# A change to a kernel

A Trainium2 kernel in raw Bass for eight cores. Each change is traced through the code before it is run; then its result is given, and at the end why.

## The inputs

From the reference program:

~~~python
D_MODEL = 1024
BATCH = 8
SEQ = 4096
DEPTH = 1
DA_HEADS = 4
DA_HEAD_DIM = 64
DA_V_DIM = 2 * DA_HEAD_DIM
DA_WIDTH = DA_HEADS * DA_V_DIM
QK_WIDTH = DA_HEADS * 2 * DA_HEAD_DIM
FT_GROUPS = 4
FT_GROUP_DIM = 128
FT_WIDTH = FT_GROUPS * FT_GROUP_DIM
MIX_WIDTH = DA_WIDTH + FT_WIDTH
IN_PROJ_WIDTH = 2 * QK_WIDTH + DA_WIDTH + FT_WIDTH
D_FF = 2816
CONV_WIDTH = 3
Q_BLOCK = 128
EPS = 1e-6
SUBLN_EPS = 1e-5
def setup_inputs(seed: int = 0) -> dict:
    key = jax.random.key(seed)
    ks = jax.random.split(key, 16)
    f32 = jnp.float32
    nrm = lambda k, shape, s: (jax.random.normal(k, shape, f32) * s)
    return {
        "x": jax.random.normal(ks[0], (BATCH, SEQ, D_MODEL), f32),
        "g_mix": 1.0 + nrm(ks[1], (DEPTH, D_MODEL), 0.02),
        "w_in": nrm(ks[2], (DEPTH, D_MODEL, IN_PROJ_WIDTH), D_MODEL ** -0.5),
        "lambda_q1": nrm(ks[3], (DEPTH, DA_HEAD_DIM), 0.1),
        "lambda_k1": nrm(ks[4], (DEPTH, DA_HEAD_DIM), 0.1),
        "lambda_q2": nrm(ks[5], (DEPTH, DA_HEAD_DIM), 0.1),
        "lambda_k2": nrm(ks[6], (DEPTH, DA_HEAD_DIM), 0.1),
        "g_subln": 1.0 + nrm(ks[7], (DEPTH, DA_V_DIM), 0.02),
        "w_ft": nrm(ks[8], (DEPTH, FT_GROUPS, FT_GROUP_DIM, FT_GROUP_DIM), FT_GROUP_DIM ** -0.5),
        "w_out": nrm(ks[9], (DEPTH, MIX_WIDTH, D_MODEL), MIX_WIDTH ** -0.5),
        "g_ffn": 1.0 + nrm(ks[10], (DEPTH, D_MODEL), 0.02),
        "w_up": nrm(ks[11], (DEPTH, D_MODEL, 2 * D_FF), D_MODEL ** -0.5),
        "w_conv": nrm(ks[12], (DEPTH, CONV_WIDTH, 2 * D_FF), CONV_WIDTH ** -0.5),
        "b_conv": nrm(ks[13], (DEPTH, 2 * D_FF), 0.01),
        "w_down": nrm(ks[14], (DEPTH, D_FF, D_MODEL), D_FF ** -0.5),
        "g_final": 1.0 + nrm(ks[15], (D_MODEL,), 0.02),
    }
~~~

## The kernel

This version passes the check below. Parts that the changes do not touch are left out, as marked.

~~~python
import math
from contextlib import ExitStack
import numpy as np
import concourse.bass as bass
import concourse.mybir as mybir
from concourse.bass_utils import run_bass_kernel_spmd
F32 = mybir.dt.float32
BF16 = mybir.dt.bfloat16
F16 = mybir.dt.float16
I32 = mybir.dt.int32
AF = mybir.ActivationFunctionType
ALU = mybir.AluOpType
AX = mybir.AxisListType
S_LEN = 4096
D = 1024
NT = S_LEN // 128
KC = D // 128
NH = 4
DFF = 2816
NCH = DFF // 128
EPS = 1e-6
SUBLN_EPS = 1e-5
LAMBDA_INIT = 0.8 - 0.6 * math.exp(0.0)
SLOPES = [2.0 ** (-8.0 * (h + 1) / NH) for h in range(NH)]
PI_IN = 3.1415925
FT_NORM = 1.0 / math.sqrt(4096.0 * 128.0)
def build_program():
    nc = bass.Bass("TRN2", target_bir_lowering=False, dynamic_dma_scratch_size=8192)
    def dr(n, shp, dt=F32, kind="ExternalInput"):
        return nc.dram_tensor(n, shp, dt, kind=kind).ap()
# ... lines 31 to 44 left out
    wup_s = nc.dram_tensor("wup_s", [NCH, 128, 2 * KC * 128], BF16).ap()
    wdn_s = nc.dram_tensor("wdn_s", [DFF, D], BF16).ap()
    wout_s = nc.dram_tensor("wout_s", [D, D], BF16).ap()
    y_s = nc.dram_tensor("y_s", [64, 128, 512], BF16).ap()
    SB0 = (nc.sbuf_base + 31) // 32 * 32
    MIX_O, CON_O, QT_O, KT_O, R_O = 0, 65536, 67584, 100352, 133120
    def at(name, shape, dt, off):
        return nc.alloc_sbuf_tensor_at(name, shape, dt, offset=SB0 + off)
    with ExitStack() as st:
        def sem(name):
            return st.enter_context(nc.semaphore(name))
# ... lines 56 to 61 left out
        ssF = at("ssF", [128, 8], F32, CON_O + 1536)
        ssE = at("ssE", [128, 4], F32, CON_O + 1568)
        ssq = at("ssqA", [128, 4], F32, CON_O + 1600)
        rden = at("rden", [128, 8], F32, CON_O + 1632)
        ssb = at("ssb", [128, 4], F32, CON_O + 1664)
        R2f = at("R2f", [128, 4], F32, CON_O + 1696)
        fpm = at("fpm", [128, NH, 2, 4], F32, CON_O + 1728)
        T2 = at("T2", [128, 64], BF16, CON_O + 1856)
        R2 = at("R2", [128, 4], I32, CON_O + 1984)
        win_sb = mixT[:, 0:4, :].rearrange("p a (b n) -> p (a b) n", n=2048)
        QT = at("QT", [128, NH, S_LEN], BF16, QT_O)
        KT = at("KT", [128, NH, S_LEN], BF16, KT_O)
        VA = at("VA", [128, NT, NH, 129], BF16, R_O)
        colb = at("colb", [128, NH, 60], F32, R_O + 33024)
        Bt = at("Bt", [128, NH, 2, 256], F16, R_O + 33984)
        ident16 = at("ident16", [128, 128], F16, R_O + 38080)
        G = at("G", [128, 4, 256], BF16, R_O + 38336)
        Qp = at("Qp", [128, 2, 2, 512], BF16, R_O + 73152)
        X_O, H_O, E_O = R_O + 40384, R_O + 56768, R_O + 77248
        NX = 3
# ... lines 82 to 101 left out
        WC = at("WC", [128, 256], F32, QT_O + 2 * 8192 + 7168)
# ... lines 103 to 105 left out
        PH = [at("PH%d" % i, [128, 8, 128], I32, X_O + 4096 * i) for i in range(4)]
        MB = at("MB", [128, 64, 128], BF16, H_O)
        Oul = at("Oul", [128, 3, 3, 387], F32, X_O)
        Zb = [at("Zb0", [128, 512], BF16, X_O + 13952), at("Zb1", [128, 512], BF16, E_O + 8192)]
# ... lines 110 to 112 left out
        Y2 = [at("Y2_%d" % i, [128, 8, 512], BF16, KT_O + 8192 * i) for i in range(3)]
# ... lines 114 to 124 left out
        pt = st.enter_context(nc.psum_tensor("pt", [128, 1024], BF16))
        pa = st.enter_context(nc.psum_tensor("pa", [128, 1024], F32))
        pb = st.enter_context(nc.psum_tensor("pb", [128, 1024], F32))
        pc = st.enter_context(nc.psum_tensor("pc", [128, 1536], F32))
        N_CONST = 5 * 16
        SC128 = 2.0 * PI_IN / 128.0
        SC64 = 2.0 * PI_IN / 64.0
        SC4096 = 2.0 * PI_IN / 4096.0
        s_wupc, s_wdnc, s_woutc, s_wcv = sem("w_upcast"), sem("w_dncast"), sem("w_outcast"), sem("w_conv")
        s_wd, s_wo, s_gffn, s_gfin = sem("w_dn"), sem("w_out"), sem("w_gffn"), sem("w_gfin")
        s_proj, s_evA, s_evD, s_vev, s_xnA = sem("a_proj"), sem("a_evA"), sem("a_evD"), sem("a_vev"), sem("a_xn")
        s_phs, s_ph, s_MB, s_G = sem("d_phs"), sem("d_ph"), sem("d_MB"), sem("d_G")
        s_qz, s_qp, s_qk, s_exp = sem("b_qz"), sem("b_qp"), sem("b_qk"), sem("b_exp")
        s_ptf, s_pte = sem("b_ptf"), sem("b_pte")
        s_yst = [sem("d_yst%d" % i) for i in range(2)]
        s_y2 = [sem("d_y2_%d" % i) for i in range(3)]
        def evicted(n):
            sp, oi = divmod(n, 12)
            if on_scalar(oi):
                return s_evA, 4 * sp + oi // 2 + 1
            return s_evD, 8 * sp + (oi // 2 + 1 if oi < 8 else oi - 8 + 5)
        def on_scalar(oi):
            return oi < 8 and oi % 2 == 0
        NSP = NT // 4
        s_iota0, s_iotaB, s_iotaF, s_const, s_lam, s_lame = sem("a_iota"), sem("a_iotaB"), sem("a_iotaF"), sem("a_const"), sem("a_lam"), sem("a_lame")
        s_pre, s_prep, s_sin, s_wfs, s_gm2 = sem("a_pre"), sem("a_prep"), sem("a_sin"), sem("a_wfs"), sem("a_gm2")
        def phases(e, c):
            if c == 0:
                e.wait_ge(s_xnA, NT)
            if c >= 4:
                e.wait_ge(s_MB, c - 3)
            for i in range(8):
                e.scalar_tensor_tensor(out=PH[c % 4][:, i, :], in0=kp[:], scalar=row[:, 8 * c + i:8 * c + i + 1], in1=offt[:], op0=ALU.mult, op1=ALU.add).then_inc(s_phs, 1)
            e.wait_ge(s_phs, 8 * (c + 1))
            e.tensor_single_scalar(out=PH[c % 4][:], in_=PH[c % 4][:], scalar=4095, op=ALU.bitwise_and).then_inc(s_ph, 1)
        def sines(e, c):
            e.wait_ge(s_ph, c + 1)
            e.activation(out=MB[:, 8 * c:8 * c + 8, :], in_=PH[c % 4][:], func=AF.Sin, scale=SC4096, bias=nbias[:, 0:1]).then_inc(s_MB, 1)
        def projection():
            s_x = [sem("a_x%d" % i) for i in range(NX)]
# ... lines 165 to 170 left out
                def load_x(t):
                    if t >= NX:
                        e.wait_ge(s_xnA, t - NX + 1)
                    e.dma_start(out=xt[t % NX][:], in_=x_d[t * 128:(t + 1) * 128, :]).then_inc(s_x[t % NX], 16)
# ... lines 175 to 185 left out
            def a_pool(e):
# ... lines 187 to 210 left out
                for n in range(2):
                    e.wait_ge(*evicted(12 * n))
                    for c in range(2):
                        rows = slice(c * 64, c * 64 + 64)
                        e.tensor_copy(out=Qp[rows, n, c, :], in_=QT[rows, 0, n * 512:(n + 1) * 512]).then_inc(s_qp, 1)
                e.wait_ge(s_xnA, NT)
                e.dma_start(out=wout_s[:, :], in_=wout_d[:, :]).then_inc(s_woutc, 16)
                for c in range(2):
                    e.dma_start(out=wdn_s[c * (DFF // 2):(c + 1) * (DFF // 2), :], in_=wdn_d[c * (DFF // 2):(c + 1) * (DFF // 2), :]).then_inc(s_wdnc, 16)
            def a_tensor(e):
                e.wait_ge(s_ident, 1)
                for sp in range(NSP + 1):
                    for tt in range(4):
                        t = sp * 4 + tt
                        if sp < NSP:
# ... lines 226 to 228 left out
                            for kc in range(KC):
                                ins = e.transpose(pt[:, kc * 128:(kc + 1) * 128], xn[t % 2][:, kc * 128:(kc + 1) * 128], ident[:])
                            ins.then_inc(s_tr, 1)
                        if sp > 0:
                            hs = (sp - 1) % 2
                            for oi in range(tt * 3, tt * 3 + 3):
# ... lines 235 to 243 left out
                                for kc in range(KC):
                                    ins = e.matmul(pc[:, bank * 512:(bank + 1) * 512], lhsT=win_sb[:, kc, col0:col0 + 128], rhs=hT[hs][:, kc, :], start=(kc == 0), stop=(kc == KC - 1))
                                ins.then_inc(s_proj, 1)
                        if t == 28:
                            e.wait_ge(s_sin, 2)
                            e.wait_ge(s_wfs, 32)
                            for g in range(4):
                                pg = pa if g < 2 else pb
                                for ri in range(2):
                                    c0 = 512 + g % 2 * 256 + ri * 128
                                    ins = e.matmul(pg[:, c0:c0 + 128], lhsT=WC[:, ri * 128:(ri + 1) * 128], rhs=wfs[g // 2][:, g % 2, :], start=True, stop=True)
                            ins.then_inc(s_gm2, 1)
                        if sp < NSP:
                            pv = pa if t % 2 == 0 else pb
# ... lines 258 to 262 left out
                            for kc in range(KC):
                                ins = e.matmul(pv[:, 0:512], lhsT=hT[sp % 2][:, kc, tt * 128:(tt + 1) * 128], rhs=win_sb[:, kc, 1024:1536], start=(kc == 0), stop=(kc == KC - 1))
                            ins.then_inc(s_v, 1)
            def a_scalar(e):
                def statistics(t):
                    c = t % 4
                    e.wait_ge(s_x[t % NX], 16 * (t // NX + 1))
                    if t >= 4:
                        e.wait_ge(s_xnA, t - 3)
                    if t >= 2:
                        e.wait_ge(s_tr, t - 1)
                    e.activation(out=xn[t % 2][:], in_=xt[t % NX][:], func=AF.Square, accum_out=ssq[:, c:c + 1]).then_inc(s_sq, 1)
                    e.wait_ge(s_var, t + 1)
                    e.activation(out=ssq[:, c:c + 1], in_=ssq[:, c:c + 1], func=AF.Ln).then_inc(s_ln, 1)
                    e.wait_ge(s_ln, t + 1)
                    e.activation(out=ssq[:, c:c + 1], in_=ssq[:, c:c + 1], func=AF.Exp, scale=-0.5).then_inc(s_rstd, 1)
                statistics(0)
                for sp in range(NSP + 1):
                    for tt in range(4):
# ... lines 282 to 284 left out
                        if t == 20:
                            e.wait_ge(s_lam, 4)
                            e.activation(out=lams[:, 2:4], in_=lams[:, 0:2], func=AF.Exp).then_inc(s_lame, 1)
                        if t == 26:
                            e.wait_ge(s_prep, 18)
                            for half in range(2):
                                e.activation(out=WC[:, half * 128:(half + 1) * 128], in_=ci2[:, half, :], func=AF.Sin, scale=SC128, bias=nbias[:, 0:1]).then_inc(s_sin, 1)
                            e.activation(out=T2[:], in_=t2_i[:], func=AF.Sin, scale=SC64, bias=nbias[:, 0:1]).then_inc(s_sin, 1)
                        if t == 21:
                            e.wait_ge(s_pre, 1)
# ... lines 295 to 297 left out
                        if sp < NSP:
                            e.wait_ge(s_tr, t + 1)
                            if tt == 0 and sp >= 2:
                                e.wait_ge(s_proj, 12 * (sp - 1))
                            e.activation(out=hT[sp % 2][:, :, tt * 128:(tt + 1) * 128], in_=pt[:].rearrange("p (k n) -> p k n", k=KC), func=AF.Copy).then_inc(s_hT, 1)
                        if sp > 0:
                            for oi in range(tt * 3, tt * 3 + 3):
                                n = (sp - 1) * 12 + oi
                                if on_scalar(oi):
                                    e.wait_ge(s_proj, n + 1)
                                    dst = (QT, KT)[oi // 4]
                                    e.activation(out=dst[:, oi % 4, (sp - 1) * 512:sp * 512], in_=pc[:, n % 3 * 512:(n % 3 + 1) * 512], func=AF.Copy).then_inc(s_evA, 1)
                                    if sp == NSP:
                                        sines(e, oi // 2)
            def a_vector(e):
                def scaled(t):
                    c = t % 4
                    e.wait_ge(s_sq, t + 1)
                    e.tensor_scalar(out=ssq[:, c:c + 1], in0=ssq[:, c:c + 1], scalar1=1.0 / D, scalar2=EPS, op0=ALU.mult, op1=ALU.add).then_inc(s_var, 1)
                    e.wait_ge(s_rstd, t + 1)
                    if t >= 2:
                        e.wait_ge(s_tr, t - 1)
                    e.scalar_tensor_tensor(out=xn[t % 2][:], in0=xt[t % NX][:], scalar=ssq[:, c:c + 1], in1=gmix[:], op0=ALU.mult, op1=ALU.mult).then_inc(s_xnA, 1)
                def constants(part):
                    if part == 0:
                        e.wait_ge(s_iotaB, 1)
# ... lines 324 to 347 left out
                    elif part == 13:
                        e.wait_ge(s_prep, 4)
                        e.tensor_scalar(out=ci[:], in0=ci[:], scalar1=pcol[:, 0:1], scalar2=None, op0=ALU.mult).then_inc(s_prep, 1)
                        e.tensor_scalar(out=ricol[:], in0=pcol[:], scalar1=64.0, scalar2=None, op0=ALU.is_ge).then_inc(s_prep, 1)
                        e.tensor_copy(out=row[:], in_=row_i[:]).then_inc(s_prep, 1)
                        e.tensor_copy(out=p64[:], in_=p64_i[:]).then_inc(s_prep, 1)
                    elif part == 14:
# ... lines 355 to 357 left out
                        e.tensor_scalar(out=offc[:, 0:1], in0=ricol[:], scalar1=-1024.0, scalar2=3072.0, op0=ALU.mult, op1=ALU.add).then_inc(s_prep, 1)
                        e.tensor_scalar(out=offc[:, 1:2], in0=ricol[:], scalar1=3072.0, scalar2=None, op0=ALU.mult).then_inc(s_prep, 1)
                        e.tensor_scalar(out=offc[:, 2:3], in0=ricol[:], scalar1=-16.0, scalar2=48.0, op0=ALU.mult, op1=ALU.add).then_inc(s_prep, 1)
                    elif part == 15:
# ... lines 362 to 368 left out
                        e.tensor_single_scalar(out=t2_i[:], in_=t2_i[:], scalar=63, op=ALU.bitwise_and).then_inc(s_prep, 1)
                    elif part == 22:
                        e.wait_ge(s_gm2, 1)
                        for i, pg in enumerate((pa, pb)):
                            e.tensor_scalar(out=G[:, 2 * i:2 * i + 2, :].rearrange("p g n -> p (g n)"), in0=pg[:, 512:1024], scalar1=FT_NORM, scalar2=None, op0=ALU.mult).then_inc(s_G, 1)
                    elif part == 16:
                        e.wait_ge(s_lame, 1)
                        e.scalar_tensor_tensor(out=lams[:, 4:5], in0=lams[:, 3:4], scalar=-LAMBDA_INIT, in1=lams[:, 2:3], op0=ALU.add, op1=ALU.subtract)
                e.memset(nbias[:], -PI_IN)
                e.wait_ge(s_iota0, 1)
                e.tensor_single_scalar(out=ident[:], in_=iota_i[:], scalar=0, op=ALU.is_equal).then_inc(s_ident, 1)
                e.wait_ge(s_gm, 16)
                scaled(0)
                for sp in range(NSP + 1):
                    for tt in range(4):
                        t = sp * 4 + tt
                        if t + 1 < NT:
                            scaled(t + 1)
                        constants(4 * sp + tt - 8)
# ... lines 388 to 398 left out
                        if sp < NSP:
                            e.wait_ge(s_v, t + 1)
                            pv = pa if t % 2 == 0 else pb
                            e.tensor_copy(out=VA[:, t, :, 0:128], in_=pv[:, 0:512].rearrange("p (h v) -> p h v", h=NH)).then_inc(s_vev, 1)
                        if t == NT - 1:
                            phases(e, 0)
            return a_sync, a_pool, a_tensor, a_scalar, a_vector
        def attention():
            s_av, s_avb, s_oev = sem("b_av"), sem("b_avb"), sem("b_oev")
            s_num, s_nrm, s_ot, s_ss, s_var, s_ln, s_rstd, s_on = (sem("b_" + n) for n in ("num", "nrm", "ot", "ss", "var", "ln", "rstd", "on"))
            ptf = pt[:].bitcast(F32)
            blocks = [(h, r) for h in range(NH) for r in range(8)]
            steps = [(n, h, r, kt) for n, (h, r) in enumerate(blocks) for kt in range(NT)]
            F0 = 24
            def group_of(n, r, kt):
                return 2 * n + (1 if kt >= 4 * r + 2 else 0)
            def closes(r, kt):
                return kt == 4 * r + 1 or kt == NT - 1
            def slot_places(r):
                opening = 4 * r + 2
                return sorted([0, opening] + [k for k in (7, 11, 15, 19, 23) if abs(k - opening) >= 3][:4])
            def unit_at(n, r, kt):
                places = slot_places(r)
                if n < 1 or kt not in places:
                    return None
                if n < F0:
                    u = 6 * (n - 1) + places.index(kt)
                    return None if u >= 128 else ("z" if u % 2 == 0 else "y", u // 2)
                m = 6 * (n - F0) + places.index(kt)
                return None if m >= 32 else ("f", m)
            TURN = 28
            uses = []
            for n, h, r, kt in steps:
                if unit_at(n, r, kt):
                    uses.append(unit_at(n, r, kt))
                if n >= 1 and kt == TURN:
                    uses.append(("turn", n - 1))
            uses.append(("turn", len(blocks) - 1))
            use_no = {u: i for i, u in enumerate(uses)}
            def combine_places(r):
                return {0: (4, 8, 12, 16), 1: (2, 8, 12, 16), 2: (2, 4, 6, 12)}.get(r, (2, 4, 6, 9))
            def acc_ap(idx):
                o0 = (idx // 3) * 512 + (idx % 3) * 129
                return pc[:, o0:o0 + 129]
            def oul(t, idx):
                return Oul[:, t, idx // 3, (idx % 3) * 129:(idx % 3) * 129 + 129]
            def oul_rows(i0):
                return Oul[:, 0, :, :].rearrange("p b v -> p (b v)")[:, i0 * 129:(i0 + 4) * 129].rearrange("p (j v) -> p j v", j=4)[:, :, 0:128]
            def out_cols(m):
                q, g = divmod(m, 4)
                return mixT[:, 4 + g, :].rearrange("p (kb kq) -> p kb kq", kq=64)[:, :, q * 8:(q + 1) * 8]
            def b_sync(e):
                e.dma_start(out=wcv[:, 0:3, :], in_=wconv_d.rearrange("t (c p) -> p t c", p=128), allow_slow_non_contiguous=True).then_inc(s_wcv, 16)
                e.dma_start(out=wcv[:, 3, :], in_=bconv_d.rearrange("(c p) -> p c", p=128), allow_slow_non_contiguous=True).then_inc(s_wcv, 16)
                for b in range(64):
                    e.wait_ge(s_pte, use_no[("y", b)] + 1)
                    e.dma_start(out=y_s[b, :, :], in_=Yb[b % 2][:]).then_inc(s_yst[b % 2], 16)
                for i in range(2):
                    e.wait_ge(s_yst[i], 16 * 32)
                src = y_s.rearrange("b (r k) c -> r b k c", r=2)
                for q in range(8):
                    if q < 3:
                        e.wait_ge(s_qk, 8 * NT * (q + 1))
                    else:
                        e.wait_ge(s_ptf, use_no[("f", 4 * q - 9)] + 1)
                    for ro in range(2):
                        e.dma_start(out=Y2[q % 3][ro * 64:(ro + 1) * 64, :, :], in_=src[ro, :, q * 8:(q + 1) * 8, :]).then_inc(s_y2[q % 3], 16)
            def b_pool(e):
                for n, (h, r) in enumerate(blocks):
                    if n >= 2:
                        e.wait_ge(s_qk, NT * (n - 1))
                        for c in range(2):
                            rows = slice(c * 64, c * 64 + 64)
                            e.tensor_copy(out=Qp[rows, n % 2, c, :], in_=QT[rows, h, r * 512:(r + 1) * 512]).then_inc(s_qp, 1)
            def turn(e, m):
                e.wait_ge(s_on, 4 * (m + 1))
                e.wait_ge(s_pte, use_no[("turn", m)])
                for j in range(4):
                    ins = e.transpose(pt[:, j * 128:(j + 1) * 128], on_t[:, j, :], ident[:])
                ins.then_inc(s_ptf, 1)
            def turn_last(e):
                turn(e, len(blocks) - 1)
            def b_tensor(e):
                def qk(si):
                    n, h, r, kt = steps[si]
                    a = kt - 4 * r
                    wrong = {0: (0, 128, 0, 128), 1: (0, 256, 0, 0), 2: (256, 512, 1, 0), 3: (384, 512, 1, 0)}.get(a)
                    ps = pa if si % 2 == 0 else pb
                    if kt == 0:
                        e.wait_ge(s_qp, 2 * (n + 1))
                    if si >= 2:
                        e.wait_ge(s_exp, si - 1)
                    for c in range(2):
                        ins = e.matmul(ps[:, c * 512:(c + 1) * 512], lhsT=KT[:, h, kt * 128:(kt + 1) * 128], rhs=Qp[:, n % 2, c, :], start=True, stop=wrong is None)
                    if wrong is not None:
                        lo, hi, side, m0 = wrong
                        for c in range(2):
                            ins = e.matmul(ps[:, c * 512 + lo:c * 512 + hi], lhsT=ident16[:], rhs=Bt[:, h, side, m0:m0 + hi - lo], start=False, stop=True)
                    ins.then_inc(s_qk, 1)
                def av(si):
                    n, h, r, kt = steps[si]
                    g = group_of(n, r, kt)
                    opens = kt == 0 or kt == 4 * r + 2
                    e.wait_ge(s_exp, si + 1)
                    for c in range(2):
                        for j in range(4):
                            idx = c * 4 + j
                            if opens and idx % 3 == 0 and g >= 1:
                                e.wait_ge(s_oev, 3 * (g - 1) + idx // 3 + 1)
                            ins = e.matmul(acc_ap(idx), lhsT=Eb[:, si % 3, c, j * 128:(j + 1) * 128], rhs=VA[:, kt, h, :], start=(opens and idx % 3 == 0), stop=(closes(r, kt) and idx in (2, 5, 7)))
                            if closes(r, kt) and idx in (2, 5):
                                ins.then_inc(s_avb, 1)
                    ins.then_inc(s_av, 1)
                def unit(kind, i):
                    e.wait_ge(s_pte, use_no[(kind, i)])
                    if kind == "z":
                        for g in range(4):
                            for ri in range(2):
                                ins = e.matmul(ptf[ri * 64:(ri + 1) * 64, g * 128:(g + 1) * 128], lhsT=mixT[:, 4 + g, i:S_LEN:64], rhs=G[:, g, ri * 128:(ri + 1) * 128], start=(g == 0), stop=(g == 3))
                    elif kind == "y":
                        ins = e.matmul(ptf, lhsT=MB[:, i, :], rhs=Zb[i % 2][:], start=True, stop=True)
                    else:
                        q, g = divmod(i, 4)
                        e.wait_ge(s_y2[q % 3], 32 * (q // 3 + 1))
                        for k in range(8):
                            ins = e.matmul(ptf[:, k * 64:(k + 1) * 64], lhsT=Y2[q % 3][:, k, g * 128:(g + 1) * 128], rhs=T2[:], start=(k == 0), stop=(k == 7))
                    ins.then_inc(s_ptf, 1)
                e.wait_ge(s_evA, 4 * NSP)
                e.wait_ge(s_evD, 8 * NSP)
                e.wait_ge(s_vev, NT)
                e.wait_ge(s_qz, 2)
                e.wait_ge(s_G, 2)
                qk(0)
                qk(1)
                e.wait_ge(s_MB, 8)
                for si, (n, h, r, kt) in enumerate(steps):
                    if si + 2 < len(steps):
                        qk(si + 2)
                    if unit_at(n, r, kt):
                        unit(*unit_at(n, r, kt))
                    av(si)
                    if kt == TURN and n >= 1:
                        turn(e, n - 1)
            def b_scalar(e):
                def rstd(m):
                    e.wait_ge(s_var, m + 1)
                    e.activation(out=ssb[:], in_=ssb[:], func=AF.Ln).then_inc(s_ln, 1)
                    e.wait_ge(s_ln, m + 1)
                    e.activation(out=ssb[:], in_=ssb[:], func=AF.Exp, scale=-0.5).then_inc(s_rstd, 1)
                e.wait_ge(s_proj, 12 * NSP)
                for c in range(4, 8):
                    sines(e, c)
                for si, (n, h, r, kt) in enumerate(steps):
                    a = kt - 4 * r
                    ps = pa if si % 2 == 0 else pb
                    e.wait_ge(s_qk, si + 1)
                    if si >= 3:
                        e.wait_ge(s_av, si - 2)
                    e.activation(out=Eb[:, si % 3, :, :].rearrange("p c n -> p (c n)"), in_=ps[:, 0:1024], func=AF.Exp, bias=colb[:, h, a + 28:a + 29], scale=0.125).then_inc(s_exp, 1)
                    if kt == 22 and n >= 1:
                        rstd(n - 1)
                rstd(len(blocks) - 1)
            def combine_part(e, m, part):
                h, r = blocks[m]
                if part == 0:
                    e.wait_ge(s_oev, 6 * (m + 1))
                    for idx in range(8):
                        e.tensor_scalar(out=oul(0, idx), in0=oul(0, idx), scalar1=fpm[:, h, 0, idx % 4:idx % 4 + 1], scalar2=None, op0=ALU.mult).then_inc(s_num, 1)
                elif part == 1:
                    for idx in range(8):
                        e.wait_ge(s_num, 16 * m + idx + 1)
                        e.scalar_tensor_tensor(out=oul(0, idx), in0=oul(1 + m % 2, idx), scalar=fpm[:, h, 1, idx % 4:idx % 4 + 1], in1=oul(0, idx), op0=ALU.mult, op1=ALU.add).then_inc(s_num, 1)
                elif part == 2:
                    e.wait_ge(s_num, 16 * (m + 1))
                    e.reciprocal(out=rden[:], in_=Oul[:, 0, :, :].rearrange("p b v -> p (b v)")[:, 128:1032:129]).then_inc(s_nrm, 1)
                    e.wait_ge(s_nrm, 9 * m + 1)
                    for idx in range(8):
                        e.tensor_scalar(out=oul(0, idx)[:, 0:128], in0=oul(0, idx)[:, 0:128], scalar1=rden[:, idx:idx + 1], scalar2=None, op0=ALU.mult).then_inc(s_nrm, 1)
                else:
                    e.wait_ge(s_nrm, 9 * (m + 1))
                    e.scalar_tensor_tensor(out=oul_rows(0), in0=oul_rows(4), scalar=lams[:, 4:5], in1=oul_rows(0), op0=ALU.mult, op1=ALU.add).then_inc(s_ot, 1)
                    e.wait_ge(s_ot, m + 1)
                    for j in range(4):
                        o_j = oul(0, j)[:, 0:128]
                        e.scalar_tensor_tensor(out=oul(0, 4 + j)[:, 0:128], in0=o_j, scalar=1.0, in1=o_j, op0=ALU.mult, op1=ALU.mult, accum_out=ssb[:, j:j + 1]).then_inc(s_ss, 1)
                    e.wait_ge(s_ss, 4 * (m + 1))
                    e.tensor_scalar(out=ssb[:], in0=ssb[:], scalar1=1.0 / 128, scalar2=SUBLN_EPS, op0=ALU.mult, op1=ALU.add).then_inc(s_var, 1)
            def combine(e, m):
                for part in range(4):
                    combine_part(e, m, part)
            def scaled_rows(e, m):
                e.wait_ge(s_rstd, m + 1)
                if m >= 1:
                    e.wait_ge(s_ptf, use_no[("turn", m - 1)] + 1)
                for j in range(4):
                    e.scalar_tensor_tensor(out=on_t[:, j, :], in0=oul(0, j)[:, 0:128], scalar=ssb[:, j:j + 1], in1=gsub[:], op0=ALU.mult, op1=ALU.mult).then_inc(s_on, 1)
            def rows_out(e, m):
                h, r = blocks[m]
                e.wait_ge(s_ptf, use_no[("turn", m)] + 1)
                e.tensor_copy(out=mixT[:, h, r * 512:(r + 1) * 512], in_=pt[:, 0:512]).then_inc(s_pte, 1)
            def b_vector(e):
                def unit_out(kind, i):
                    e.wait_ge(s_ptf, use_no[(kind, i)] + 1)
                    if kind == "z":
                        e.tensor_copy(out=Zb[i % 2][:], in_=ptf).then_inc(s_pte, 1)
                    elif kind == "y":
                        if i >= 2:
                            e.wait_ge(s_yst[i % 2], 16 * (i // 2))
                        e.tensor_copy(out=Yb[i % 2][:], in_=ptf).then_inc(s_pte, 1)
                    else:
                        e.tensor_copy(out=out_cols(i), in_=ptf.rearrange("p (k n) -> p n k", k=8)).then_inc(s_pte, 1)
                phases(e, 7)
                e.wait_ge(s_MB, 8)
                for si, (n, h, r, kt) in enumerate(steps):
                    if closes(r, kt):
                        g = group_of(n, r, kt)
                        if kt == NT - 1:
                            t = 0
                            if n >= 1:
                                e.wait_ge(s_on, 4 * n)
                        else:
                            t = 1 + n % 2
                            if n >= 2:
                                e.wait_ge(s_num, 16 * (n - 1))
                        for bk in range(3):
                            w_ = 387 if bk < 2 else 258
                            if bk < 2:
                                e.wait_ge(s_avb, 2 * g + bk + 1)
                            else:
                                e.wait_ge(s_av, si + 1)
                            e.tensor_copy(out=Oul[:, t, bk, 0:w_], in_=pc[:, bk * 512:bk * 512 + w_]).then_inc(s_oev, 1)
                    if unit_at(n, r, kt):
                        unit_out(*unit_at(n, r, kt))
                    if n >= 1:
                        for part, place in enumerate(combine_places(r)):
                            if kt == place:
                                combine_part(e, n - 1, part)
                        if kt == 26:
                            scaled_rows(e, n - 1)
                        if kt == TURN:
                            rows_out(e, n - 1)
            return (b_sync, b_pool, b_tensor, b_scalar, b_vector), (steps, blocks, uses, use_no, turn_last, combine, scaled_rows, rows_out)
        def mlp(steps, blocks, uses, use_no, turn_last, combine, scaled_rows, rows_out):
            NB = 8
            HU = 2 * NCH
# ... lines 644 to 650 left out
            HEAD = 5
            up_buf = (pc, pa, pb)
            def fronts_of(b):
                return list(range(4 * b + HEAD, min(4 * b + HEAD + 4, NT)))
            def banks(q):
                return up_buf[q % 3][:, 0:1024].rearrange("p (h n) -> p h n", h=2)
            def f_sync(e):
                def load_wup(n):
                    if n >= 3:
                        e.wait_ge(s_up, 2 * (n - 2))
                    e.dma_start(out=wup[n % 3][:].rearrange("p a k c -> p (a k c)"), in_=wup_s[n % NCH, :, :]).then_inc(s_wup[n % 3], 16)
                def load_x(T):
                    if T >= NX1:
                        e.wait_ge(s_y[T % NX1], 16 * (T // NX1))
                    e.dma_start(out=x1[:, T % NX1, :], in_=x_d[T * 128:(T + 1) * 128, :]).then_inc(s_x[T % NX1], 16)
                def store_y(g):
                    e.wait_ge(s_yn, g + 1)
                    e.dma_start(out=y_d[g * 128:(g + 1) * 128, :], in_=x1[:, g % NX1, :]).then_inc(s_y[g % NX1], 16)
                e.wait_ge(s_qp, 2 * 16)
                e.wait_ge(s_woutc, 16)
                for c in range(4):
                    e.dma_start(out=Wout[:, 2 * c:2 * c + 2, :], in_=wout_s[c * 256:(c + 1) * 256, :].rearrange("(k p) n -> p k n", p=128)).then_inc(s_wo, 16)
                e.wait_ge(s_qp, 2 * 24)
                e.wait_ge(s_wupc, 16 * 2 * KC)
                load_wup(0)
                load_wup(1)
                e.wait_ge(s_ptf, use_no[("f", 31)] + 1)
                for T in range(HEAD):
                    load_x(T)
                e.wait_ge(s_qk, len(steps))
                e.dma_start(out=gffn[:], in_=gffn_d.partition_broadcast(128)).then_inc(s_gffn, 16)
                e.wait_ge(s_pte, len(uses))
                e.dma_start(out=gfin[:], in_=gfin_d.partition_broadcast(128)).then_inc(s_gfin, 16)
                for b in range(NB):
# ... lines 685 to 699 left out
                for slot in range(NX1):
                    e.wait_ge(s_y[slot], 16 * len(range(slot, NT, NX1)))
            def f_pool(e):
                e.wait_ge(s_wdnc, 32)
                e.wait_ge(s_pte, len(uses))
                for i in range(NCH):
                    e.dma_start(out=Wdn[:, i, :], in_=wdn_s[i * 128:(i + 1) * 128, :]).then_inc(s_wd, 16)
                for u in range(NB * NCH):
                    b, i = divmod(u, NCH)
                    if i == 0 and b >= 1:
                        e.wait_ge(s_down, 8 * b)
                    e.wait_ge(s_silu, u + 1)
                    e.wait_ge(s_cnv, 4 * (u + 1))
                    e.tensor_tensor(out=aT[:, i, :], in0=tgv[u % 3][:, 0, :, :].rearrange("p h n -> p (h n)"), in1=tgv[u % 3][:, 1, :, :].rearrange("p h n -> p (h n)"), op=ALU.mult).then_inc(s_aT, 1)
            def f_tensor(e):
                def out_proj(T):
                    pp = pa if T % 2 == 0 else pb
                    if T >= 2:
                        e.wait_ge(s_x1, T - 1)
                    for half in range(2):
                        for kc in range(KC):
                            ins = e.matmul(pp[:, half * 512:(half + 1) * 512], lhsT=mixT[:, kc, T * 128:(T + 1) * 128], rhs=Wout[:, kc, half * 512:(half + 1) * 512], start=(kc == 0), stop=(kc == KC - 1))
                    ins.then_inc(s_outp, 1)
                def turn(T):
                    e.wait_ge(s_xn, T + 1)
                    if T >= 1:
                        e.wait_ge(s_h2T, T)
                    else:
                        e.wait_ge(s_pte, len(uses))
                    for kc in range(KC):
                        ins = e.transpose(pt[:, kc * 128:(kc + 1) * 128], xn2[T % 2][:, kc * 128:(kc + 1) * 128], ident[:])
                    ins.then_inc(s_tr, 1)
                def up(b, i, gv):
                    q = 2 * i + gv
# ... lines 734 to 738 left out
                    for half in range(2):
                        if i == 0 and gv == 0:
                            e.wait_ge(s_h2T, 4 * b + 3 if half == 0 else min(4 * b + 5, NT))
                        lo, hi = b * 512 + half * 256 - 1, b * 512 + half * 256 + 257
                        o = 0
# ... lines 744 to 749 left out
                def down(g):
                    b, j = divmod(g, 4)
                    if g >= 1:
                        e.wait_ge(s_res, g)
                    for half in range(2):
                        for i in range(NCH):
                            if j == 0 and half == 0:
                                e.wait_ge(s_aT, b * NCH + i + 1)
                            ins = e.matmul(pc[:, half * 512:(half + 1) * 512], lhsT=aT[:, i, j * 128:(j + 1) * 128], rhs=Wdn[:, i, half * 512:(half + 1) * 512], start=(i == 0), stop=(i == NCH - 1))
                        ins.then_inc(s_down, 1)
# ... lines 760 to 794 left out
                def square(T):
                    e.wait_ge(s_x1, T + 1)
                    if T >= 2:
                        e.wait_ge(s_tr, T - 1)
                    c = T % 8
                    e.activation(out=xn2[T % 2][:], in_=x1[:, T % NX1, :], func=AF.Square, accum_out=ssF[:, c:c + 1]).then_inc(s_sq, 1)
                    e.wait_ge(s_var, T + 1)
                    e.activation(out=ssF[:, c:c + 1], in_=ssF[:, c:c + 1], func=AF.Ln).then_inc(s_ln, 1)
                    e.wait_ge(s_ln, T + 1)
                    e.activation(out=ssF[:, c:c + 1], in_=ssF[:, c:c + 1], func=AF.Exp, scale=-0.5).then_inc(s_rstd, 1)
                def transposed(T):
                    e.wait_ge(s_tr, T + 1)
                    e.activation(out=mixT[:, :, T * 128:(T + 1) * 128], in_=pt[:].rearrange("p (k m) -> p k m", k=KC), func=AF.Copy).then_inc(s_h2T, 1)
                def final_rstd(g):
                    j = g % 4
                    e.wait_ge(s_res, g + 1)
                    if g >= 4:
                        e.wait_ge(s_yn, g - 3)
                    e.activation(out=junkF[:], in_=x1[:, g % NX1, :], func=AF.Square, accum_out=ssE[:, j:j + 1]).then_inc(s_sqE, 1)
                    e.wait_ge(s_varE, g + 1)
                    e.activation(out=ssE[:, j:j + 1], in_=ssE[:, j:j + 1], func=AF.Ln).then_inc(s_lnE, 1)
                    e.wait_ge(s_lnE, g + 1)
                    e.activation(out=ssE[:, j:j + 1], in_=ssE[:, j:j + 1], func=AF.Exp, scale=-0.5).then_inc(s_rstdE, 1)
                def silu(u):
                    e.wait_ge(s_cnv, 4 * u + 2)
                    e.activation(out=tgv[u % 3][:, 0, :, :], in_=tgv[u % 3][:, 0, :, :], func=AF.Silu).then_inc(s_silu, 1)
# ... lines 821 to 848 left out
                def residual(T):
                    pp = pa if T % 2 == 0 else pb
                    xs = x1[:, T % NX1, :]
                    e.wait_ge(s_x[T % NX1], 16 * (T // NX1 + 1))
                    e.wait_ge(s_outp, T + 1)
                    e.tensor_tensor(out=xs, in0=xs, in1=pp[:], op=ALU.add).then_inc(s_x1, 1)
                def normed(T):
                    xs = x1[:, T % NX1, :]
                    c = T % 8
                    e.wait_ge(s_sq, T + 1)
                    e.tensor_scalar(out=ssF[:, c:c + 1], in0=ssF[:, c:c + 1], scalar1=1.0 / D, scalar2=EPS, op0=ALU.mult, op1=ALU.add).then_inc(s_var, 1)
                    e.wait_ge(s_rstd, T + 1)
                    e.scalar_tensor_tensor(out=xn2[T % 2][:], in0=xs, scalar=ssF[:, c:c + 1], in1=gffn[:], op0=ALU.mult, op1=ALU.mult).then_inc(s_xn, 1)
# ... lines 862 to 916 left out
        def sync(e):
            a_sync(e)
            b_sync(e)
            f_sync(e)
        def pool(e):
            a_pool(e)
            b_pool(e)
            f_pool(e)
        def tensor(e):
            a_tensor(e)
            b_tensor(e)
            f_tensor(e)
        def scalar(e):
            a_scalar(e)
            b_scalar(e)
            f_scalar(e)
        def vector(e):
            a_vector(e)
            b_vector(e)
            f_vector(e)
# ... lines 937 to 943 left out
def kernel(**inputs):
    nc = build_program()
    x = np.asarray(inputs["x"], dtype=np.float32)
    B = x.shape[0]
# ... lines 948 to 961 left out
~~~

## The check

Each version is built for the chip and then run in the instruction-level simulator with its race detector on. The run must end, and the outputs must be finite and agree with the reference within bounds. A version can fail by a data race, a semaphore race, a deadlock, NaN or inf, wrong values, a read of memory that it has not written, or a refusal by the build. The simulator fills memory that was never written with NaN and refuses most reads of bytes that still belong to an earlier tile.

## Change 1, to the kernel above

~~~diff
--- before.py
+++ after.py
@@ -68,6 +68,7 @@
         fpm = at("fpm", [128, NH, 2, 4], F32, CON_O + 1728)
         T2 = at("T2", [128, 64], BF16, CON_O + 1856)
         R2 = at("R2", [128, 4], I32, CON_O + 1984)
+        mhalf = at("mhalf", [128, 4], F32, CON_O + 2016)
         win_sb = mixT[:, 0:4, :].rearrange("p a (b n) -> p (a b) n", n=2048)
         QT = at("QT", [128, NH, S_LEN], BF16, QT_O)
         KT = at("KT", [128, NH, S_LEN], BF16, KT_O)
@@ -136,6 +137,7 @@
         s_phs, s_ph, s_MB, s_G = sem("d_phs"), sem("d_ph"), sem("d_MB"), sem("d_G")
         s_qz, s_qp, s_qk, s_exp = sem("b_qz"), sem("b_qp"), sem("b_qk"), sem("b_exp")
         s_ptf, s_pte = sem("b_ptf"), sem("b_pte")
+        s_mhalf = sem("w_mhalf")
         s_yst = [sem("d_yst%d" % i) for i in range(2)]
         s_y2 = [sem("d_y2_%d" % i) for i in range(3)]
         def evicted(n):
@@ -375,6 +377,7 @@
                         e.wait_ge(s_lame, 1)
                         e.scalar_tensor_tensor(out=lams[:, 4:5], in0=lams[:, 3:4], scalar=-LAMBDA_INIT, in1=lams[:, 2:3], op0=ALU.add, op1=ALU.subtract)
                 e.memset(nbias[:], -PI_IN)
+                e.memset(mhalf[:], -0.5).then_inc(s_mhalf, 1)
                 e.wait_ge(s_iota0, 1)
                 e.tensor_single_scalar(out=ident[:], in_=iota_i[:], scalar=0, op=ALU.is_equal).then_inc(s_ident, 1)
                 e.wait_ge(s_gm, 16)
@@ -405,38 +408,40 @@
             return a_sync, a_pool, a_tensor, a_scalar, a_vector
         def attention():
             s_av, s_avb, s_oev = sem("b_av"), sem("b_avb"), sem("b_oev")
-            s_num, s_nrm, s_ot, s_ss, s_var, s_ln, s_rstd, s_on = (sem("b_" + n) for n in ("num", "nrm", "ot", "ss", "var", "ln", "rstd", "on"))
+            s_num, s_nrm, s_ot, s_ss, s_var, s_rstd, s_on = (sem("b_" + n) for n in ("num", "nrm", "ot", "ss", "var", "rstd", "on"))
             ptf = pt[:].bitcast(F32)
             blocks = [(h, r) for h in range(NH) for r in range(8)]
             steps = [(n, h, r, kt) for n, (h, r) in enumerate(blocks) for kt in range(NT)]
-            F0 = 24
+            F0 = 23
             def group_of(n, r, kt):
                 return 2 * n + (1 if kt >= 4 * r + 2 else 0)
             def closes(r, kt):
                 return kt == 4 * r + 1 or kt == NT - 1
-            def slot_places(r):
-                opening = 4 * r + 2
-                return sorted([0, opening] + [k for k in (7, 11, 15, 19, 23) if abs(k - opening) >= 3][:4])
-            def unit_at(n, r, kt):
-                places = slot_places(r)
-                if n < 1 or kt not in places:
+            def slot_places(r, count):
+                free = [k for k in range(NT) if not 4 * r - 2 <= k <= 4 * r + 1 and k not in (28, 29)]
+                return [free[i * len(free) // count] for i in range(count)]
+            def piece_at(n, r, kt):
+                count = 9 if n < F0 else 18
+                places = slot_places(r, count)
+                if kt not in places:
                     return None
                 if n < F0:
-                    u = 6 * (n - 1) + places.index(kt)
-                    return None if u >= 128 else ("z" if u % 2 == 0 else "y", u // 2)
-                m = 6 * (n - F0) + places.index(kt)
-                return None if m >= 32 else ("f", m)
+                    b, k = divmod(9 * n + places.index(kt), 3)
+                    return None if b >= 64 else (("z", b), 0, 1) if k == 0 else (("y", b), k - 1, 2)
+                m, k = divmod(18 * (n - F0) + places.index(kt), 4)
+                return None if m >= 32 else (("f", m), k, 4)
             TURN = 28
             uses = []
             for n, h, r, kt in steps:
-                if unit_at(n, r, kt):
-                    uses.append(unit_at(n, r, kt))
+                at_kt = piece_at(n, r, kt)
+                if at_kt and at_kt[1] == 0:
+                    uses.append(at_kt[0])
                 if n >= 1 and kt == TURN:
                     uses.append(("turn", n - 1))
             uses.append(("turn", len(blocks) - 1))
             use_no = {u: i for i, u in enumerate(uses)}
-            def combine_places(r):
-                return {0: (4, 8, 12, 16), 1: (2, 8, 12, 16), 2: (2, 4, 6, 12)}.get(r, (2, 4, 6, 9))
+            def combine_places():
+                return range(2, 18, 2)
             def acc_ap(idx):
                 o0 = (idx // 3) * 512 + (idx % 3) * 129
                 return pc[:, o0:o0 + 129]
@@ -464,12 +469,22 @@
                     for ro in range(2):
                         e.dma_start(out=Y2[q % 3][ro * 64:(ro + 1) * 64, :, :], in_=src[ro, :, q * 8:(q + 1) * 8, :]).then_inc(s_y2[q % 3], 16)
             def b_pool(e):
+                def rstd(m, copies=2 * len(blocks)):
+                    e.wait_ge(s_qp, copies)
+                    e.wait_ge(s_var, m + 1)
+                    e.tensor_tensor(out=ssb[:], in0=ssb[:], in1=mhalf[:], op=ALU.pow).then_inc(s_rstd, 1)
+                e.wait_ge(s_mhalf, 1)
                 for n, (h, r) in enumerate(blocks):
                     if n >= 2:
                         e.wait_ge(s_qk, NT * (n - 1))
+                        if n >= 3:
+                            e.wait_ge(s_rstd, n - 2)
                         for c in range(2):
                             rows = slice(c * 64, c * 64 + 64)
                             e.tensor_copy(out=Qp[rows, n % 2, c, :], in_=QT[rows, h, r * 512:(r + 1) * 512]).then_inc(s_qp, 1)
+                        rstd(n - 2, 2 * (n + 1))
+                rstd(len(blocks) - 2)
+                rstd(len(blocks) - 1)
             def turn(e, m):
                 e.wait_ge(s_on, 4 * (m + 1))
                 e.wait_ge(s_pte, use_no[("turn", m)])
@@ -509,20 +524,24 @@
                             if closes(r, kt) and idx in (2, 5):
                                 ins.then_inc(s_avb, 1)
                     ins.then_inc(s_av, 1)
-                def unit(kind, i):
-                    e.wait_ge(s_pte, use_no[(kind, i)])
+                def piece(unit, k, count):
+                    kind, i = unit
+                    if k == 0:
+                        e.wait_ge(s_pte, use_no[unit])
                     if kind == "z":
                         for g in range(4):
                             for ri in range(2):
                                 ins = e.matmul(ptf[ri * 64:(ri + 1) * 64, g * 128:(g + 1) * 128], lhsT=mixT[:, 4 + g, i:S_LEN:64], rhs=G[:, g, ri * 128:(ri + 1) * 128], start=(g == 0), stop=(g == 3))
                     elif kind == "y":
-                        ins = e.matmul(ptf, lhsT=MB[:, i, :], rhs=Zb[i % 2][:], start=True, stop=True)
+                        ins = e.matmul(ptf[:, k * 256:(k + 1) * 256], lhsT=MB[:, i, :], rhs=Zb[i % 2][:, k * 256:(k + 1) * 256], start=(k == 0), stop=(k == 1))
                     else:
                         q, g = divmod(i, 4)
-                        e.wait_ge(s_y2[q % 3], 32 * (q // 3 + 1))
-                        for k in range(8):
-                            ins = e.matmul(ptf[:, k * 64:(k + 1) * 64], lhsT=Y2[q % 3][:, k, g * 128:(g + 1) * 128], rhs=T2[:], start=(k == 0), stop=(k == 7))
-                    ins.then_inc(s_ptf, 1)
+                        if k == 0:
+                            e.wait_ge(s_y2[q % 3], 32 * (q // 3 + 1))
+                        for j in (2 * k, 2 * k + 1):
+                            ins = e.matmul(ptf[:, j * 64:(j + 1) * 64], lhsT=Y2[q % 3][:, j, g * 128:(g + 1) * 128], rhs=T2[:], start=(j == 0), stop=(j == 7))
+                    if k == count - 1:
+                        ins.then_inc(s_ptf, 1)
                 e.wait_ge(s_evA, 4 * NSP)
                 e.wait_ge(s_evD, 8 * NSP)
                 e.wait_ge(s_vev, NT)
@@ -534,17 +553,12 @@
                 for si, (n, h, r, kt) in enumerate(steps):
                     if si + 2 < len(steps):
                         qk(si + 2)
-                    if unit_at(n, r, kt):
-                        unit(*unit_at(n, r, kt))
+                    if piece_at(n, r, kt):
+                        piece(*piece_at(n, r, kt))
                     av(si)
                     if kt == TURN and n >= 1:
                         turn(e, n - 1)
             def b_scalar(e):
-                def rstd(m):
-                    e.wait_ge(s_var, m + 1)
-                    e.activation(out=ssb[:], in_=ssb[:], func=AF.Ln).then_inc(s_ln, 1)
-                    e.wait_ge(s_ln, m + 1)
-                    e.activation(out=ssb[:], in_=ssb[:], func=AF.Exp, scale=-0.5).then_inc(s_rstd, 1)
                 e.wait_ge(s_proj, 12 * NSP)
                 for c in range(4, 8):
                     sines(e, c)
@@ -555,28 +569,28 @@
                     if si >= 3:
                         e.wait_ge(s_av, si - 2)
                     e.activation(out=Eb[:, si % 3, :, :].rearrange("p c n -> p (c n)"), in_=ps[:, 0:1024], func=AF.Exp, bias=colb[:, h, a + 28:a + 29], scale=0.125).then_inc(s_exp, 1)
-                    if kt == 22 and n >= 1:
-                        rstd(n - 1)
-                rstd(len(blocks) - 1)
             def combine_part(e, m, part):
                 h, r = blocks[m]
-                if part == 0:
+                some = range(4 * (part % 2), 4 * (part % 2) + 4)
+                if part < 2:
                     e.wait_ge(s_oev, 6 * (m + 1))
-                    for idx in range(8):
+                    for idx in some:
                         e.tensor_scalar(out=oul(0, idx), in0=oul(0, idx), scalar1=fpm[:, h, 0, idx % 4:idx % 4 + 1], scalar2=None, op0=ALU.mult).then_inc(s_num, 1)
-                elif part == 1:
-                    for idx in range(8):
+                elif part < 4:
+                    for idx in some:
                         e.wait_ge(s_num, 16 * m + idx + 1)
                         e.scalar_tensor_tensor(out=oul(0, idx), in0=oul(1 + m % 2, idx), scalar=fpm[:, h, 1, idx % 4:idx % 4 + 1], in1=oul(0, idx), op0=ALU.mult, op1=ALU.add).then_inc(s_num, 1)
-                elif part == 2:
-                    e.wait_ge(s_num, 16 * (m + 1))
-                    e.reciprocal(out=rden[:], in_=Oul[:, 0, :, :].rearrange("p b v -> p (b v)")[:, 128:1032:129]).then_inc(s_nrm, 1)
-                    e.wait_ge(s_nrm, 9 * m + 1)
-                    for idx in range(8):
+                elif part < 6:
+                    if part == 4:
+                        e.wait_ge(s_num, 16 * (m + 1))
+                        e.reciprocal(out=rden[:], in_=Oul[:, 0, :, :].rearrange("p b v -> p (b v)")[:, 128:1032:129]).then_inc(s_nrm, 1)
+                        e.wait_ge(s_nrm, 9 * m + 1)
+                    for idx in some:
                         e.tensor_scalar(out=oul(0, idx)[:, 0:128], in0=oul(0, idx)[:, 0:128], scalar1=rden[:, idx:idx + 1], scalar2=None, op0=ALU.mult).then_inc(s_nrm, 1)
-                else:
+                elif part == 6:
                     e.wait_ge(s_nrm, 9 * (m + 1))
                     e.scalar_tensor_tensor(out=oul_rows(0), in0=oul_rows(4), scalar=lams[:, 4:5], in1=oul_rows(0), op0=ALU.mult, op1=ALU.add).then_inc(s_ot, 1)
+                else:
                     e.wait_ge(s_ot, m + 1)
                     for j in range(4):
                         o_j = oul(0, j)[:, 0:128]
@@ -584,7 +598,7 @@
                     e.wait_ge(s_ss, 4 * (m + 1))
                     e.tensor_scalar(out=ssb[:], in0=ssb[:], scalar1=1.0 / 128, scalar2=SUBLN_EPS, op0=ALU.mult, op1=ALU.add).then_inc(s_var, 1)
             def combine(e, m):
-                for part in range(4):
+                for part in range(8):
                     combine_part(e, m, part)
             def scaled_rows(e, m):
                 e.wait_ge(s_rstd, m + 1)
@@ -627,10 +641,11 @@
                             else:
                                 e.wait_ge(s_av, si + 1)
                             e.tensor_copy(out=Oul[:, t, bk, 0:w_], in_=pc[:, bk * 512:bk * 512 + w_]).then_inc(s_oev, 1)
-                    if unit_at(n, r, kt):
-                        unit_out(*unit_at(n, r, kt))
+                    at_kt = piece_at(n, r, kt)
+                    if at_kt and at_kt[1] == at_kt[2] - 1:
+                        unit_out(*at_kt[0])
                     if n >= 1:
-                        for part, place in enumerate(combine_places(r)):
+                        for part, place in enumerate(combine_places()):
                             if kt == place:
                                 combine_part(e, n - 1, part)
                         if kt == 26:
~~~

### Trace

1. Diff in order.
- `mhalf` is added: [128, 4] F32 at `CON_O + 2016`.
- `s_mhalf` is added, with a memset on the vector engine that increments it.
- `s_ln` is removed from attention and `F0` goes from 24 to 23.
- `slot_places` and `unit_at` become `slot_places(r, count)` and `piece_at`. Units on `pt` are cut into pieces: z 1, y 2, f 4.
- `uses` records a unit at its piece 0.
- `combine_places` becomes eight places, 2 to 16.
- `b_pool` gets `rstd` with a pow, plus waits on `s_qp`, `s_var`, `s_rstd` and `s_mhalf`.
- `piece` replaces `unit` in `b_tensor`, and `b_scalar` loses `rstd`.
- `combine_part` has eight parts, and `b_vector` evicts at a unit's last piece.

2. Space for `mhalf`. It takes bytes 2016 to 2032 after `CON_O`. The region ends at `QT_O` = 67584 = `CON_O` + 2048, and `R2` ends at 2000. Some constants are declared in left-out lines, so a clash with one of those cannot be ruled in or out. Its writer is the memset with `.then_inc(s_mhalf, 1)`, and its reader is Pool after `e.wait_ge(s_mhalf, 1)`. The name is written before it is read.

3. Pool `rstd`. Is `ssb` ordered between engines? Vector part 7 ends with the `tensor_scalar` that increments `s_var` to m + 1. Pool waits `s_var, m + 1`, writes `ssb`, and increments `s_rstd`. `scaled_rows` waits `s_rstd, m + 1`. The next overwrite of `ssb` by part 7 comes later on vector, after that wait. The operands are SBUF tensors of four fp32 each, so Pool touches no PSUM. Whether Pool takes `ALU.pow` in a tensor_tensor the Trainium skill does not say.

4. Can Pool hold the attention up? At n = 2 it waits `s_qk` 32, makes copies (`s_qp` 6), then `rstd(0, 6)` waits `s_var` 1, which vector gives in block 1 at kt 16. Tensor needs `s_qp` 6 only at block 2. At n = 3 it waits `s_qk` 64 and `s_rstd` 1, both met in block 1. At n = 31, `rstd(29, 64)`, then 30 and 31 after the loop. `scaled_rows(n - 1)` at kt 26 of block n needs `rstd(n - 1)`, which Pool issues after the copies for block n + 1; these wait `s_qk` NT * n, already past. This chain moves.

5. Combine parts. In `some`, parts 0 and 1 cover idx 0 to 3 and 4 to 7, giving eight increments of `s_num`; parts 2 and 3 give eight more, waiting 16m + idx + 1. Part 4 adds the reciprocal and four, part 5 four, so `s_nrm` rises by 9 per block as before. Parts 6 and 7 share `s_ot`. Places 2, 4, ..., 16 all come before kt 26. The counts agree with the waits.

6. The y pieces. Piece 0 writes `ptf` columns 0 to 255 with start, piece 1 columns 256 to 511 without. The start clears the has_written bits of the whole 2 KiB bank over the written quadrants, so piece 1 finds its bits clear and overwrites, as the Trainium skill's PSUM page states. The f pieces do the same: only j = 0 starts, and the columns are disjoint.

7. Between a unit's pieces the one bank `pt` must belong to that unit. The turn uses the same bank at kt 28: `if kt == TURN and n >= 1: turn(e, n - 1)`. Question: can a unit be open across kt 28? First the region n < 23, count 9. For r = 1 to 6 `free` has 26 entries; indices i*26//9 are 0, 2, 5, 8, 11, 14, 17, 20, 23, and `free[23]` = 27. For r = 0 the 28 entries start at 2 and index 24 gives 26; for r = 7 index 24 gives 24. All are below 28. Nine pieces are three whole z/y pairs, so no unit crosses a block. Unit y 63 ends at piece 191, in block 21. This part closes.

8. Now n >= 23, count 18. Block 23 is h = 2, r = 7. The exclusion is kt 26 to 29, so `free` is 0 to 25, 30, 31: 28 entries. Index i*28//18 for i = 16 is 448//18 = 24, giving kt 24; for i = 17 it is 476//18 = 26, giving kt 30. The unit of piece 16 is `divmod(18 * 0 + 16, 4)` = (4, 0): unit f 4, first piece, at kt 24. Piece 17 is (4, 1) at kt 30. Pieces 18 and 19 are (4, 2) and (4, 3) in block 24. So f 4 is open at kt 28 of block 23.

9. Follow it through the counts. In `uses`, f 4 is appended at kt 24 (its k is 0), with some number U. At kt 28 turn 22 is appended as U + 1. On tensor, piece 0 of f 4 waits `s_pte` U, which the eviction of f 3 supplies, and does not increment `s_ptf`, because `if k == count - 1` is false for k = 0.
At kt 28 tensor runs `turn(e, 22)`, with `e.wait_ge(s_pte, use_no[("turn", m)])`, that is `s_pte` >= U + 1. The increment that brings `s_pte` to U + 1 is f 4's `unit_out`, which vector issues only at the place where `at_kt[1] == at_kt[2] - 1`, piece 3 in block 24. It waits `s_ptf` >= U + 1.
That increment comes from tensor's piece 3, behind the blocked turn in tensor's own program order. Vector reaches kt 28 of block 23 and waits in `rows_out` for `s_ptf` U + 2, which the turn itself would give. Neither can advance.

10. Could another increment lift `s_pte`? Its writers are `unit_out` and `rows_out`, both on vector in `uses` order; the one before f 4 leaves it at U. Pool, scalar and sync add nothing to it. Were f 4 not stuck, sync's `s_ptf` waits for later q would also stand behind it. The cycle depends on no timing.

11. Does anything earlier stop the run? f units 0 to 3 need `Y2[0]`, loaded after `s_qk` 256 and all 64 stores, finished soon after block 21. The piece of f 4 needs `Y2[1]` after `s_qk` 512, also met. Block 0 now runs z and y units, after `s_MB` 8 and `s_G` 2. Where `Yb` lies is left out.

12. Weighing. The certain fault is in block 23: tensor waits at turn 22 while f 4 is open, and f 4's closing pieces stand after that wait. The unseen `Yb` address and pow on Pool are only possible faults and rest on nothing printed. The forecast is a deadlock, met on every schedule.

Verdict before the run: it deadlocks (chance of passing: 3 in 100).

### Result

The version deadlocked.

~~~text
DeadlockException: Deadlock detected!
simulate(): machine quiescent with 5 timeline(s) still parked — deadlock:
  Core 0: PE waits for DVE, DVE waits for PE.
  Core 0: PE is stuck at I-13678 (EventSemaphore, just before kernel.py:492): b_pte (Sem122) is 154 and must be >= 155. DVE I-33527 (TensorCopy, kernel.py:612) would add 1, but comes 1 instruction after I-33526, where DVE is stuck; 37 more instructions would add to it.
  Core 0: DVE is stuck at I-33526 (EventSemaphore, just before kernel.py:612): b_ptf (Sem121) is 154 and must be >= 156. PE I-13682 (Matmult, kernel.py:492) would add 1, but comes 4 instructions after I-13678, where PE is stuck; 37 more instructions would add to it.
  Core 0: ACT is stuck at I-28642 (EventSemaphore, just before kernel.py:571): b_qk (Sem119) is 767 and must be >= 768. PE I-13687 (Matmult, kernel.py:511) would add 1, but comes 9 instructions after I-13678, where PE is stuck; 256 more instructions would add to it.
  Core 0: PL is stuck at I-1054 (EventSemaphore, just before kernel.py:484): b_qk (Sem119) is 767 and must be >= 768. PE I-13687 (Matmult, kernel.py:511) would add 1, but comes 9 instructions after I-13678, where PE is stuck; 256 more instructions would add to it.
  Core 0: SP is stuck at I-336 (EventSemaphore, just before kernel.py:470): b_qk (Sem119) is 767 and must be >= 768. PE I-13687 (Matmult, kernel.py:511) would add 1, but comes 9 instructions after I-13678, where PE is stuck; 256 more instructions would add to it.
~~~

## Trying a fix

Steps 8 and 9 found it: U is 154, so PE's wait for `b_pte` 155 is `turn(e, 22)`, while DVE waits for `b_ptf` 156 in `rows_out`. Blocks 25, 27 and 29 repeat the slip. Every f unit must open and close between two turns.

~~~diff
--- before.py
+++ after.py
@@ -419,8 +419,8 @@
                 return kt == 4 * r + 1 or kt == NT - 1
             def slot_places(r, count):
-                free = [k for k in range(NT) if not 4 * r - 2 <= k <= 4 * r + 1 and k not in (28, 29)]
+                free = [k for k in range(TURN) if not 4 * r - 2 <= k <= 4 * r + 1]
                 return [free[i * len(free) // count] for i in range(count)]
             def piece_at(n, r, kt):
-                count = 9 if n < F0 else 18
+                count = 9 if n < F0 else 16
                 places = slot_places(r, count)
                 if kt not in places:
@@ -429,5 +429,5 @@
                     b, k = divmod(9 * n + places.index(kt), 3)
                     return None if b >= 64 else (("z", b), 0, 1) if k == 0 else (("y", b), k - 1, 2)
-                m, k = divmod(18 * (n - F0) + places.index(kt), 4)
+                m, k = divmod(16 * (n - F0) + places.index(kt), 4)
                 return None if m >= 32 else (("f", m), k, 4)
             TURN = 28
~~~

Sixteen pieces make four whole f units per block, all placed below `TURN`; blocks 23 to 30 hold all 32. At least 24 free places keep places distinct, and nine z/y pieces remain three whole pairs. `Y2` loads precede their units by at least a block. The message shows Pool past many pow calls. The new risk is the later end of f 31 and any fault hidden in the MLP; both look small. Chance of passing: 88 in 100.

The patched version passed the check.

The run confirms the three edits together, not each alone, and the patched version was not run on a chip. They cure the fault. "Blocks 25, 27 and 29 repeat the slip" is true but short: in blocks 24, 26 and 28 the last unit also opens before kt 28 and closes at kt 30. Given up are kt 30 and 31 and two f pieces per block; A unit could instead have opened at kt 30 and closed in the next block before its turn; that was not tried.

## Why change 1 failed

The rule is in the code and the message: an engine does not pass its own wait. Before the change each unit was issued whole at one kt, with its `s_ptf` increment, and evicted at that same kt, so no turn could fall inside it. A chip would hang too: the Trainium skill's page on hangs lists unsatisfiable semaphore waits.

The trace in hindsight. The forecast was right. Step 8 decided it.

Step 9 is false in three places. One is "`s_ptf` U + 2, which the turn itself would give". U is 154; the turn alone would raise the count from 154 to 155, and 156 also needs f 4's last piece. Another is "That increment comes from tensor's piece 3", said of `s_ptf` U + 1: in tensor's program order the turn's own increment stands before piece 3 and would be the one to reach 155. The third is "The increment that brings `s_pte` to U + 1 is f 4's `unit_out`", and step 10 repeats it with "both on vector in `uses` order". In vector's program order `rows_out` for turn 22 comes before f 4's `unit_out`, and the message names that copy, one instruction after the stuck wait, as the next increment of `b_pte`. The cycle stands regardless.

Step 10's "sync's `s_ptf` waits for later q would also stand behind it" holds only from q = 4. For q = 3 the wait is f 3's, 154, already met; sync is parked earlier, on `b_qk` 768.

Steps 2, 11 and 12 left open an address clash, `Yb` and pow on Pool. The patched version keeps all three and passed, which settles them for the simulator only.

To carry over. When work on one shared buffer is cut into pieces numbered at the first piece, check for every block that no other user's place falls between a unit's first and last piece. A unit may cross into the next block as long as that holds; whole units per block, all placed below `TURN`, are one simple way to secure it.
